# A change to a kernel

A Trainium2 kernel in raw Bass. Each change is traced through the code before it is run; then its result is given, and at the end why.

## The inputs

From the reference program:

~~~python
D_MODEL = 1024
BATCH = 1
SEQ = 1024
DEPTH = 2
GRID_W = 64
CTX_LEN = 256
HEAD_DIM = 64
Q_BLOCK = 128
WINDOW = 128
ROPE_THETA = 10000.0
RMS_EPS = 1e-6
GN_EPS = 64e-5
N_EVEN = (DEPTH + 1) // 2
N_ODD = DEPTH // 2
A_HEADS = D_MODEL // (2 * HEAD_DIM)
A_KV_HEADS = A_HEADS // 4
B_HEADS = D_MODEL // (2 * HEAD_DIM)
B_LORA = 64
A_WIDTH = A_HEADS * HEAD_DIM
A_KV_WIDTH = A_KV_HEADS * HEAD_DIM
B_WIDTH = B_HEADS * HEAD_DIM
B_PROJ = 3 * B_WIDTH + 4 * B_LORA
EVEN_IN = A_WIDTH + 2 * A_KV_WIDTH + B_PROJ + A_WIDTH + B_WIDTH
EVEN_MIX = A_WIDTH + B_WIDTH
C_HEADS = D_MODEL // HEAD_DIM
C_KV_HEADS = C_HEADS // 4
C_WIDTH = C_HEADS * HEAD_DIM
C_KV_WIDTH = C_KV_HEADS * HEAD_DIM
ODD_IN = C_WIDTH + 2 * C_KV_WIDTH + C_WIDTH
kernel_name = 'hybrid_dit_gqa_rwkv7_swa_prefix'
_drawn_inputs = setup_inputs
def setup_inputs(seed: int = 0) -> dict:
    key = jax.random.key(seed)
    ks = jax.random.split(key, 27)
    f32 = jnp.float32
    D = D_MODEL
    def nrm(k, shape, s):
        return jax.random.normal(k, shape, f32) * s
    return {
        'x': nrm(ks[0], (BATCH, SEQ, D), 1.0),
        'c': nrm(ks[1], (BATCH, D), 1.0),
        'ctx': nrm(ks[2], (BATCH, CTX_LEN, D), 1.0),
        'c_ctx': nrm(ks[3], (D,), 1.0),
        'w_mod': nrm(ks[4], (DEPTH, D, 3 * D), 0.5 * D ** -0.5),
        'b_mod': nrm(ks[5], (DEPTH, 3 * D), 0.01),
        'g_pre': 1.0 + nrm(ks[6], (DEPTH, D), 0.05),
        'g_post': 1.0 + nrm(ks[7], (DEPTH, D), 0.05),
        'w_in_even': nrm(ks[8], (N_EVEN, D, EVEN_IN), D ** -0.5),
        'w_out_even': nrm(ks[9], (N_EVEN, EVEN_MIX, D), EVEN_MIX ** -0.5),
        'qn_a': 1.0 + nrm(ks[10], (N_EVEN, HEAD_DIM), 0.05),
        'kn_a': 1.0 + nrm(ks[11], (N_EVEN, HEAD_DIM), 0.05),
        'mu_b': jax.random.uniform(ks[12], (N_EVEN, B_PROJ), f32, 0.1, 0.9),
        'w0_b': nrm(ks[13], (N_EVEN, 2, B_WIDTH), 0.5),
        'w2_b': nrm(ks[14], (N_EVEN, 2, B_LORA, B_WIDTH), B_LORA ** -0.5),
        'a0_b': nrm(ks[15], (N_EVEN, 2, B_WIDTH), 0.5),
        'a2_b': nrm(ks[16], (N_EVEN, 2, B_LORA, B_WIDTH), B_LORA ** -0.5),
        'kk_b': 0.85 + nrm(ks[17], (N_EVEN, B_WIDTH), 0.05),
        'ka_b': 1.0 + nrm(ks[18], (N_EVEN, B_WIDTH), 0.05),
        'rk_b': nrm(ks[19], (N_EVEN, B_HEADS, HEAD_DIM), 0.1),
        'gn_w_b': 1.0 + nrm(ks[20], (N_EVEN, B_WIDTH), 0.05),
        'gn_b_b': nrm(ks[21], (N_EVEN, B_WIDTH), 0.01),
        'w_in_odd': nrm(ks[22], (N_ODD, D, ODD_IN), D ** -0.5),
        'w_out_odd': nrm(ks[23], (N_ODD, C_WIDTH, D), C_WIDTH ** -0.5),
        'qn_c': 1.0 + nrm(ks[24], (N_ODD, HEAD_DIM), 0.05),
        'kn_c': 1.0 + nrm(ks[25], (N_ODD, HEAD_DIM), 0.05),
        'sink_c': nrm(ks[26], (N_ODD, C_HEADS), 0.5),
    }
def setup_inputs(seed=0):
    import zlib
    import numpy as np
    out = dict(_drawn_inputs(seed))
    spreads = {}
    factors = {'g_post': 2.842,
     'qn_a': 8.0,
     'kn_a': 8.0,
     'kk_b': 6.764,
     'ka_b': 2.721,
     'gn_w_b': 4.337,
     'gn_b_b': 8.0,
     'qn_c': 8.0,
     'kn_c': 8.0,
     'sink_c': 8.0}
    for name, (base, spread) in spreads.items():
        noise = np.random.default_rng([zlib.crc32(name.encode()), seed]).standard_normal(out[name].shape)
        drawn = base * np.exp(spread * noise) if base else spread * noise
        out[name] = __import__('jax').numpy.asarray(drawn.astype(out[name].dtype))
    for name, factor in factors.items():
        out[name] = (out[name] * factor).astype(out[name].dtype)
    return out
~~~

## The kernel

This version passes the check below. Parts that the changes do not touch are left out, as marked.

~~~python
from contextlib import ExitStack
import numpy as np
import concourse.bass as bass
from concourse import mybir
F32 = mybir.dt.float32
F32R = mybir.dt.float32r
ALU = mybir.AluOpType
ACT = mybir.ActivationFunctionType
AX = mybir.AxisListType.X
AXS = mybir.AxisListType.XY
P = 128
D = 1024
SEQ = 1024
CTX = 256
TOK = SEQ + CTX
NT = TOK // P
# ... lines 17 to 19 left out
HD = 64
# ... lines 21 to 33 left out
R = 4
# ... lines 35 to 50 left out
def constant_tables():
    p = np.arange(P)
    s, t = p[:, None], p[None, :]
    parts = [np.eye(P), ((s // HD) == (t // HD)) * 1.0]
# ... lines 55 to 59 left out
    parts.append(np.vstack([np.eye(HD)] * 2))
# ... lines 61 to 64 left out
    parts += [sel.reshape(P, -1), np.ones((P, P))]
# ... lines 66 to 130 left out
        loaded, sig, silu, stored = st.sems("loaded", "sig", "silu", "stored")
# ... lines 132 to 183 left out
def projected(nc, name, l, src_x, src_ctx, g_pre, mod, w, jobs, gains, consts, mu=None):
# ... lines 185 to 212 left out
    with Stage(nc, name) as st:
# ... lines 214 to 218 left out
        ident = st.sb("ident", [P, P])
# ... lines 220 to 245 left out
        (loaded, gp_in, readied, gained, squared, rooted, inverted, scaled, shifted, turned, high, low, w_high, w_low, summed,
         taken, sig, gated, v_turned, v_moved) = st.sems(
            "loaded", "gp_in", "readied", "gained", "squared", "rooted", "inverted", "scaled", "shifted", "turned", "high",
# ... lines 249 to 285 left out
        with nc.Block() as block:
            @block.sync
            def _(sp):
# ... lines 289 to 298 left out
                sp.dma_start(gp, g_pre[l:l + 1, :].to_broadcast([P, D])).then_inc(gp_in, 16)
                for r in range(2):
                    sp.dma_start(gain[:, r], mod[l, r:r + 1, D:2 * D].to_broadcast([P, D])).then_inc(gp_in, 16)
                    sp.dma_start(shift[:, r], mod[l, r:r + 1, 0:D].to_broadcast([P, D])).then_inc(gp_in, 16)
                load_x(1)
                load_x(2)
                sp.dma_start(ident[:], consts[:, C_ID:C_ID + P]).then_inc(loaded, 16)
# ... lines 306 to 325 left out
            def _(act):
# ... lines 327 to 337 left out
                def keep_high(t):
                    act.wait_ge(turned, t + 1)
# ... lines 340 to 400 left out
            def _(pool):
# ... lines 402 to 405 left out
                def add(t):
                    pool.wait_ge(scaled, t + 1)
                    pool.tensor_tensor(xn[:, t % NX], xn[:, t % NX], shift[:, which_of(t)], ALU.add).then_inc(shifted, 1)
# ... lines 409 to 485 left out
            def _(dve):
# ... lines 487 to 490 left out
                def first(t):
# ... lines 492 to 497 left out
                    if t >= NX:
                        dve.wait_ge(turned, t - NX + 1)
# ... lines 500 to 594 left out
            def _(pe):
                pe.wait_ge(loaded, 128)
                def turn(t):
                    pe.wait_ge(shifted, t + 1)
                    if t >= 2:
                        pe.wait_ge(low, t - 1)
                    for k in range(KC):
                        last = pe.transpose(tr[t % 2][:, k, :], xn[:, t % NX, k * P:(k + 1) * P], ident[:])
                    last.then_inc(turned, 1)
# ... lines 604 to 625 left out
                def turn_back(u):
# ... lines 627 to 631 left out
                    for c in range(n // P):
                        last = pe.transpose(vt[:, c * P:(c + 1) * P], xs[:, xs_rank[u] % 2, c * P:(c + 1) * P], ident[:])
# ... lines 634 to 644 left out
def decayed_streams(nc, rkvz, w0, w2, a0, a2, k_k, k_a, r_k, consts, streams, wcs, vtok, bonus):
    SPANS = ((0, 512), (512, 512), (1024, 256))
    with Stage(nc, "decay") as st:
        ones = st.sb("ones", [P, P])
        ident = st.sb("ident", [P, P])
# ... lines 650 to 661 left out
        sig, rate, cum, before, e_in, e_to, e_from = (
            st.sb(n, [P, TOK]) for n in ("sig", "rate", "cum", "before", "e_in", "e_to", "e_from"))
# ... lines 664 to 670 left out
        loaded, ready, zin, tanhed = st.sems("loaded", "ready", "zin", "tanhed")
# ... lines 672 to 674 left out
        names = ("squared", "even_in", "odd_in", "even_read", "odd_read", "clamped", "inverted", "unit",
                 "rated", "summed", "shifted", "exp_in", "exp_to", "exp_from", "r_done", "a_done", "mixed", "km_done",
                 "k_done", "b_made", "b_done", "totals", "out_stored", "bon_sum", "bon_done", "bon_stored",
                 "sig_used", "v_stored", "tot_stored")
        S = {n: st.sem(n) for n in names}
        with nc.Block() as block:
            @block.sync
            def _(sp):
                sp.dma_start(ones[:], consts[:, C_ONES:C_ONES + P]).then_inc(loaded, 16)
                sp.dma_start(ident[:], consts[:, C_ID:C_ID + P]).then_inc(loaded, 16)
# ... lines 685 to 702 left out
            def _(act):
# ... lines 704 to 706 left out
                def step(i, s, b):
# ... lines 708 to 713 left out
                    for d in range(2):
# ... lines 715 to 726 left out
                        act.wait_ge(S["shifted"], n + 1)
# ... lines 728 to 770 left out
            def _(dve):
# ... lines 772 to 774 left out
                def step(i, s, b):
# ... lines 776 to 783 left out
                    for d in range(2):
# ... lines 785 to 794 left out
                        dve.tensor_tensor(before[:], cum[:], rate[:], ALU.subtract).then_inc(S["shifted"], 1)
# ... lines 796 to 823 left out
            def _(pe):
# ... lines 825 to 830 left out
                def step(i, s, b):
                    pe.wait_ge(S["squared"], b + 1)
                    pe.wait_ge(S["even_read"], b * 3)
                    spans(even, ones[:], sq).then_inc(S["even_in"], 1)
# ... lines 835 to 842 left out
                    for t in range(NT):
                        last = pe.transpose(odd[:, t * P:(t + 1) * P], rkv[:, s, 2, t * P:(t + 1) * P], ident[:])
                    last.then_inc(S["odd_in"], 1)
                two_slots(pe, PAIRS, step)
def chunked_scan(nc, streams, wcs, vtok, consts, ydir):
# ... lines 848 to 850 left out
    with Stage(nc, "scan") as st:
        ident = st.sb("ident", [P, P])
        eye = st.sb("eye", [P, HD])
# ... lines 854 to 858 left out
        V = [st.sb(f"V{s}", [P, 2, 2 * P]) for s in range(6)]
# ... lines 860 to 877 left out
        (turned, turn_read, gram_in, gram_read, shifted, diagonal, started, off_done, av_in, av_read, x0_in, x0_read,
         p_in, p_read, eq_in, eq_read, z_in, state_new, out_read) = st.sems(
            "turned", "turn_read", "gram_in", "gram_read", "shifted", "diagonal", "started", "off_done", "av_in", "av_read",
# ... lines 881 to 899 left out
        with nc.Block() as block:
            @block.sync
            def _(sp):
# ... lines 903 to 907 left out
                def load_values(j):
                    s, r = j % 6, j % 2
                    for d in range(2):
                        sp.dma_start(V[s][:, d], vtok[tile(j, d) * P:(tile(j, d) + 1) * P, 2 * r * P:2 * (r + 1) * P]
# ... lines 912 to 927 left out
                sp.dma_start(ident[:], consts[:, C_ID:C_ID + P]).then_inc(ident_in, 16)
# ... lines 929 to 932 left out
                sp.dma_start(eye[:], consts[:, C_SUM:C_SUM + HD]).then_inc(masks_in, 16)
# ... lines 934 to 936 left out
                for s in range(2):
                    for c in range(2):
                        for h in range(2):
                            for d in range(2):
                                u = unit(h, d, 0)
                                sp.dma_start(RI[s][half_of(c), u:u + 2, half_of(1 - c)],
                                             consts[0:HD, C_ID:C_ID + HD][:, None, :].to_broadcast([HD, 2, HD])).then_inc(eyes_in, 16)
# ... lines 944 to 970 left out
            def _(pool):
                pool.wait_ge(masks_in, 48)
                def masks(j):
                    s = j % 2
                    triangles = LA[s][:, :, 0, :]
                    pool.wait_ge(shifted, j + 1)
                    if j >= 1:
                        pool.wait_ge(started, j)
                    pool.tensor_tensor(DG[:], LB[:], lmask[:, 0:1, :].to_broadcast([P, NU, HD]), ALU.mult).then_inc(diagonal, 1)
# ... lines 980 to 982 left out
                    pool.tensor_tensor(XT[j % 3][:], eye[:, None, :].to_broadcast([P, NU, HD]), DG[:],
                                       ALU.subtract).then_inc(started, 1)
                    for k in range(LEVELS):
                        if j >= 2:
                            pool.wait_ge(y_in[s], climbed(j - 2, LEVELS, k + 1))
                        pool.tensor_tensor(off[s][:, k], triangles, lmask[:, k + 1:k + 2, :].to_broadcast([P, NU, HD]),
# ... lines 989 to 992 left out
            def _(act):
                def turned_out(j, f):
                    src = gram[:, f % 2].rearrange("p (q h k) -> p h q k", q=4, h=2)
                    act.wait_ge(turned, 3 * j + f + 1)
# ... lines 997 to 1007 left out
                def shift(j):
# ... lines 1009 to 1013 left out
                    last.then_inc(shifted, 1)
# ... lines 1015 to 1069 left out
            def _(dve):
                dve.wait_ge(masks_in, 48)
                def masked_gram(j, d):
# ... lines 1073 to 1078 left out
                    for c in range(2):
                        dve.tensor_tensor(reads[half_of(c), :, 4 * d:4 * d + 4, half_of(c)], seen[half_of(c), :, :, 0],
                                          gmask[half_of(c), d, 0][:, None, None, :].to_broadcast([HD, 2, 4, HD]), ALU.mult)
                    dve.tensor_tensor(LA[s][:].rearrange("p (h q) b n -> p h (q b) n", h=2)[:, :, 4 * d:4 * d + 4], seen[:, :, :, 1],
                                      gmask[:, d, 1][:, None, None, :].to_broadcast([P, 2, 4, HD]), ALU.mult).then_inc(gram_read, 1)
# ... lines 1084 to 1101 left out
                def read(j, x):
# ... lines 1103 to 1106 left out
                    for d in range(2):
                        half = half_of(1 - (x ^ d))
                        decays = wend[half, d, r, :, :, tile(j, d)].rearrange("p h g -> p (h g)")
                        last = dve.tensor_tensor(state[half, d, r], sums[d][half, x],
                                                 decays[:, :, None].to_broadcast([HD, 4, HD]), ALU.mult)
# ... lines 1112 to 1137 left out
            def _(pe):
                def values_of(j, u, half):
                    h, d, g = u // 4, u // 2 % 2, u % 2
                    return V[j % 6][half, d, (g * 2 + h) * HD:(g * 2 + h + 1) * HD]
                def pairs():
                    return [(u, c) for u in range(NU) for c in range(2)]
                def turn(j, f):
# ... lines 1145 to 1152 left out
                    for q in range(4):
                        last = pe.transpose(gram[:, f % 2, q * P:(q + 1) * P], L[s][:, q // 2, q % 2, (f + 1) * P:(f + 2) * P], ident[:])
                    last.then_inc(turned, 1)
# ... lines 1156 to 1170 left out
                def first(j):
# ... lines 1172 to 1175 left out
                    for u, c in pairs():
                        last = pe.matmul(small[s][half_of(c), u, :], XT[j % 3][half_of(1 - c), u, :], eye[half_of(1 - c), :],
# ... lines 1178 to 1265 left out
                            if j is not None:
                                last = eq_one(j, 1, u, c)
                        for v in range(2 * u, 2 * u + 2):
                            for c in range(2):
                                if other is not None:
                                    last_av = av_one(other, v, c)
                    if j is not None:
                        last.then_inc(eq_in, 1)
                    if other is not None:
                        last_av.then_inc(av_in, 1)
                def z(j, x):
                    s, r = j % 2, j % 2
                    if x == 0:
                        pe.wait_ge(eq_read, 2 * j + 2)
                        if j == 0:
                            pe.wait_ge(zero_in, 16)
                    if 2 * j + x:
                        pe.wait_ge(state_new, 2 * j + x)
                        pe.wait_ge(out_read, 2 * j + x)
                    for h in range(2):
                        for g in range(2):
                            for n in range(3):
                                for d in range(2):
                                    u, half = unit(h, d, g), half_of(x ^ d)
                                    for o in range(2):
                                        to, cols = sums[d][half_of(o), x, h * 2 + g, :], half_of(o)
                                        if n == 0:
                                            pe.matmul(to, U[j % 4][half, u, 0, cols], PD[s][half, u, HD:P], start=True, stop=False)
                                        elif n == 1:
                                            pe.matmul(to, U[j % 4][half, u, 1, cols], values_of(j, u, half), start=False, stop=False)
                                        else:
                                            last = pe.matmul(to, EQ[s][half, u, cols], state[half, d, r, h * 2 + g, :],
                                                             start=False, stop=True)
                    last.then_inc(z_in, 1)
                pe.wait_ge(ident_in, 16)
                pe.wait_ge(masks_in, 48)
                def period(a, b, c, d):
                    if c is not None:
                        y_of(c, 3)
                    if a is not None:
                        turn(a, 0)
                        turn(a, 1)
                    if b is not None:
                        first(b)
                    if c is not None:
                        x_of(c, 3)
                    if a is not None:
                        turn(a, 2)
                    if b is not None:
                        y_of(b, 0)
                    if c is not None:
                        y_of(c, 4)
                    if d is not None:
                        z(d, 0)
                    if b is not None:
                        x_of(b, 0)
                    if c is not None:
                        last_level(c)
                    if a is not None:
                        grams(a, 0)
                    if b is not None:
                        y_of(b, 1)
                    if c is not None:
                        p(c)
                    if b is not None:
                        x_of(b, 1)
                    if a is not None:
                        grams(a, 1)
                    if c is not None:
                        eq_and_y(c, b, 2)
                    elif b is not None:
                        y_of(b, 2)
                    if d is not None:
                        z(d, 1)
                    if b is not None:
                        x_of(b, 2)
                    if a is not None or c is not None:
                        eq_and_av(c, a)
                under_way(pe, period)
def attention(nc, name, qst, kst, vrows, consts, orows, ngroups, units, edge=None, sink=None, prepare=None):
# ... lines 1346 to 1351 stand in the diff
    spans = [1 if len(x) < 8 else 2 for x in tiles_of]
    pieces = [R * n for n in spans]
    first_piece = [sum(pieces[:i]) for i in range(UN + 1)]
    LEAD = 3 * max(len(x) for x in tiles_of) // 2 if not window else 10
    HW = HD + 1
    def step_of(i, q):
        return base[i] - LEAD + q * len(tiles_of[i]) // pieces[i]
    def due(s):
        return [(i, q) for i in range(UN) if base[i] - LEAD <= s <= base[i] for q in range(pieces[i]) if step_of(i, q) == s]
    def after_top(s, n):
        return [i for i in range(UN) if step_of(i, pieces[i] - 1) + n == s]
    def unit_at(s):
        i = max(k for k in range(UN) if base[k] <= s)
        return i, s - base[i]
    def ends_at(s):
        return [i for i in range(UN) if base[i + 1] - 1 == s]
    with Stage(nc, name) as st:
        ident = st.sb("ident", [P, P])
        ones = st.sb("ones", [P, P])
        ones_r = st.sb("ones_r", [P, P], F32R)
        K = st.sb("K", [P, ngroups, TOK], F32R)
        KL = st.sb("KL", [P, ngroups, TOK], F32R)
        V = st.sb("V", [P, NT, ngroups, HW])
        Q = st.sb("Q", [P, NSLOT, R * P], F32R)
        QM = st.sb("QM", [P, NSLOT, R * P], F32R)
        p = st.sb("p", [P, NP_, R * P])
        top = st.sb("top", [P, NSLOT, 2, R])
        top1 = st.sb("top1", [P, NSLOT, R])
        ntop = st.sb("ntop", [P, NSLOT, R], F32R)
        shift = st.sb("shift", [P, 2, R * P], F32R)
        rinv = st.sb("rinv", [P, 2, R])
        res = st.sb("res", [P, 4, R, HD])
        if window:
            masks = st.sb("masks", [P, 2, P], F32R)
            masks_raw = st.sb("masks_raw", [P, 2, P])
            eye = st.sb("eye", [P, P], F32R)
            sinks = st.sb("sinks", [P, ngroups * R])
            sinks_up = st.sb("sinks_up", [P, ngroups * R])
            nsinks_up = st.sb("nsinks_up", [P, ngroups * R])
            sd = st.sb("sd", [P, NSLOT, R])
            se = st.sb("se", [P, NSLOT, R])
            den = st.sb("den", [P, 2, R])
        if prepare:
            w, w_hi, w_lo = prepare
            w_raw = st.sb("w_raw", [P, KC, BLK])
            w_in, w_high, w_low = st.sems("w_in", "w_high", "w_low")
        score = st.ps("score", [P, 2, 512])
        turned = [st.ps(f"turned{b}", [P, R * P]) for b in range(NTURN)]
        outs = [st.ps(f"outs{b}", [P, R * HW]) for b in range(2)]
        (loaded, rounded, sinked, scored, topped, negated, ntopped, shifted, sink_d, sink_e, spread, lowered,
         turned_in, expd, pv_done, denned, inverted, out_done) = st.sems(
            "loaded", "rounded", "sinked", "scored", "topped", "negated", "ntopped", "shifted", "sink_d",
            "sink_e", "spread", "lowered", "turned_in", "expd", "pv_done", "denned", "inverted", "out_done")
        k_in, kl_in, v_in = (st.sems(*(f"{n}{g}" for g in range(ngroups))) for n in ("k_in", "kl_in", "v_in"))
        q_in = st.sems(*(f"q_in{s}" for s in range(NSLOT)))
        stored = st.sems(*(f"stored{s}" for s in range(4)))
        NCONST = 4 if window else 2
        START = -LEAD
        with nc.Block() as block:
            @block.sync
            def _(sp):
                sp.dma_start(ident[:], consts[:, C_ID:C_ID + P]).then_inc(loaded, 16)
                sp.dma_start(ones[:], consts[0:1, C_ALL:C_ALL + P].to_broadcast([P, P])).then_inc(loaded, 16)
                def load(i):
                    u, s = units[i], i % NSLOT
                    if i >= NSLOT:
                        sp.wait_ge(turned_in, base[i - NSLOT + 1])
                    src = qst[u["tile"], u["group"]]
                    sp.dma_start(Q[:, s].bitcast(F32), src).then_inc(q_in[s], 16)
                    sp.dma_start(QM[0:HD, s].bitcast(F32), src[0:HD]).then_inc(q_in[s], 16)
                def load_group(g):
                    sp.dma_start(K[:, g].bitcast(F32), kst[:, 0, g]).then_inc(k_in[g], 16)
                    if g == 0:
                        load(0)
                        load(1)
                    sp.dma_start(KL[0:HD, g].bitcast(F32), kst[0:HD, 1, g]).then_inc(kl_in[g], 16)
                    sp.dma_start(V[:, :, g, 0:HD], vrows[:, g * HD:(g + 1) * HD].rearrange("(t p) n -> p t n", p=P)).then_inc(v_in[g], 16)
                load_group(0)
                if window:
                    sp.dma_start(masks_raw[:], edge.rearrange("a p n -> p a n")).then_inc(loaded, 16)
                    sp.dma_start(sinks[:], sink.rearrange("(a n) -> a n", a=1).to_broadcast([P, ngroups * R])
                                 ).then_inc(loaded, 16)
                for i in range(2, min(4, UN)):
                    load(i)
                for g in range(1, ngroups):
                    load_group(g)
                def finish(i):
                    u, s = units[i], i % 4
                    sp.wait_ge(out_done, i + 1)
                    sp.dma_start(orows[u["tile"] * P:(u["tile"] + 1) * P, u["group"] * R * HD:(u["group"] + 1) * R * HD],
                                 res[:, s].rearrange("p r d -> p (r d)")).then_inc(stored[s], 16)
                for i in range(UN):
                    if i + 4 < UN:
                        load(i + 4)
                    finish(i)
                for s in range(4):
# ... lines 1448 to 1468 stand in the diff
                    pool.wait_ge(w_in, b * 16 + 16)
                    pool.tensor_copy(w_hi[:, :, cols], w_raw[:]).then_inc(w_high, 1)
                    pool.wait_ge(w_high, b + 1)
                    pool.tensor_tensor(w_lo[:, :, cols], w_raw[:], w_hi[:, :, cols].bitcast(F32), ALU.subtract).then_inc(w_low, 1)
            @block.scalar
            def _(act):
                act.wait_ge(loaded, 16 * NCONST)
                def exponent(s):
                    act.wait_ge(turned_in, s + 1)
                    if s >= NP_:
                        act.wait_ge(pv_done, s - NP_ + 1)
                    act.activation(p[:, s % NP_], turned[s % NTURN][:], ACT.Exp, scale=SCALE).then_inc(expd, 1)
                def lower(i):
                    act.wait_ge(spread, i + 1)
                    act.activation(QM[HD:P, i % NSLOT], score[HD:P, 0], ACT.Copy).then_inc(lowered, 1)
                    if window:
                        act.wait_ge(sink_d, i + 1)
                        if i >= NSLOT:
                            act.wait_ge(out_done, i - NSLOT + 1)
                        act.activation(se[:, i % NSLOT], sd[:, i % NSLOT], ACT.Exp, scale=SCALE).then_inc(sink_e, 1)
                for s in range(START, total):
                    for i in after_top(s, 2):
                        lower(i)
                    if 0 <= s + 1 < total:
                        exponent(s + 1)
            @block.vector
            def _(dve):
                dve.wait_ge(loaded, 16 * NCONST)
                if window:
                    dve.tensor_scalar(sinks_up[:], sinks[:], 1.0 / SCALE, None, ALU.mult).then_inc(sinked, 1)
                    dve.tensor_scalar(nsinks_up[:], sinks[:], -1.0 / SCALE, None, ALU.mult).then_inc(sinked, 1)
                    dve.wait_ge(sinked, 2)
                def highest(i, q):
                    r, x = q // spans[i], q % spans[i]
                    n = first_piece[i] + q
                    width = len(tiles_of[i]) * P // spans[i] // 2
                    dve.wait_ge(scored, n + 1)
                    if q == 0 and i >= NSLOT:
                        dve.wait_ge(ntopped, i - NSLOT + 1)
                    dve.tensor_reduce(top[:, i % NSLOT, x, r:r + 1], score[:, :, 0:width], AXS, ALU.max).then_inc(topped, 1)
                def turn(i):
                    s, g = i % NSLOT, units[i]["group"]
                    dve.wait_ge(topped, first_piece[i + 1])
                    if i >= 2:
                        dve.wait_ge(spread, i - 1)
                    if window:
                        if i >= NSLOT:
                            dve.wait_ge(sink_d, i - NSLOT + 1)
                        dve.scalar_tensor_tensor(ntop[:, s], top[:, s, 0], -1.0, nsinks_up[:, g * R:g * R + R], ALU.mult, ALU.min
                                                 ).then_inc(ntopped, 1)
                    elif spans[i] == 1:
                        dve.tensor_scalar(ntop[:, s], top[:, s, 0], -1.0, None, ALU.mult).then_inc(ntopped, 1)
                    else:
                        dve.tensor_scalar(top1[:, s], top[:, s, 1], -1.0, None, ALU.mult).then_inc(negated, 1)
                        dve.wait_ge(negated, sum(n == 2 for n in spans[:i + 1]))
                        dve.scalar_tensor_tensor(ntop[:, s], top[:, s, 0], -1.0, top1[:, s], ALU.mult, ALU.min).then_inc(ntopped, 1)
                    dve.wait_ge(ntopped, i + 1)
                    dve.tensor_tensor(shift[:, i % 2].rearrange("p (r n) -> p r n", r=R), ident[:, None, :].to_broadcast([P, R, P]),
                                      ntop[:, s, :, None].bitcast(F32).to_broadcast([P, R, P]), ALU.mult).then_inc(shifted, 1)
                    if window:
                        if i >= NSLOT:
                            dve.wait_ge(sink_e, i - NSLOT + 1)
                        dve.tensor_tensor(sd[:, s], ntop[:, s].bitcast(F32), sinks_up[:, g * R:g * R + R], ALU.add
                                          ).then_inc(sink_d, 1)
                def finish(i):
                    out = outs[i % 2].rearrange("p (r d) -> p r d", d=HW)
                    sums = out[:, :, HD]
                    dve.wait_ge(pv_done, base[i + 1])
                    if window:
                        dve.wait_ge(sink_e, i + 1)
                        dve.tensor_tensor(den[:, i % 2], sums, se[:, i % NSLOT], ALU.add).then_inc(denned, 1)
                        dve.wait_ge(denned, i + 1)
                        sums = den[:, i % 2]
                    dve.reciprocal(rinv[:, i % 2], sums).then_inc(inverted, 1)
                    dve.wait_ge(inverted, i + 1)
                    if i >= 4:
                        dve.wait_ge(stored[i % 4], i // 4 * 16)
                    dve.tensor_tensor(res[:, i % 4], out[:, :, 0:HD], rinv[:, i % 2, :, None].to_broadcast([P, R, HD]),
                                      ALU.mult).then_inc(out_done, 1)
                for s in range(START, total + 3):
                    for i, q in due(s):
                        highest(i, q)
                    for i in after_top(s, 1):
                        turn(i)
                    for i in ends_at(s - 1):
                        finish(i)
# ... lines 1555 to 1560 stand in the diff
                        pe.wait_ge(topped, seen["topped"])
                    if seen["lowered"]:
                        pe.wait_ge(lowered, seen["lowered"])
                def measure(i, q):
                    u, s, g = units[i], i % NSLOT, units[i]["group"]
                    r, x = q // spans[i], q % spans[i]
                    width = len(tiles_of[i]) * P // spans[i] // 2
                    lhs = Q[:, s, r * P:(r + 1) * P]
                    if q == 0:
                        pe.wait_ge(k_in[g], 16)
                        pe.wait_ge(q_in[s], (i // NSLOT + 1) * 32)
                    if window:
                        kts = [kt for kt, _ in u["edges"]]
                        wide = len(kts) * P
                        step = (kts[-1] - kts[0]) if len(kts) > 1 else 1
                        edges = K[:, g].rearrange("p (t n) -> p t n", n=P)[:, kts[0]:kts[-1] + 1:step]
                        to = score[:, 0, 0:wide].rearrange("p (t n) -> p t n", n=P)
                        which = [w for _, w in u["edges"]]
                        pe.matmul(to, lhs, edges, start=True, stop=False)
                        pe.matmul(to, eye[:], masks[:, which[0]:which[-1] + 1], start=False, stop=True)
                        mid, ctx0 = u["plain"][0] * P, u["plain"][1] * P
                        pe.matmul(score[:, 0, wide:width], lhs, K[:, g, ctx0:ctx0 + width - wide], start=True, stop=True)
                        pe.matmul(score[:, 1, 0:P], lhs, K[:, g, mid:mid + P], start=True, stop=True)
                        last = pe.matmul(score[:, 1, P:width], lhs, K[:, g, ctx0 + width - wide:ctx0 + 2 * P], start=True, stop=True)
                    else:
                        for b in range(2):
                            c0 = u["plain"][0] * P + (x * 2 + b) * width
                            last = pe.matmul(score[:, b, 0:width], lhs, K[:, g, c0:c0 + width], start=True, stop=True)
                    last.then_inc(scored, 1)
                def broadcast(i):
                    pe.wait_ge(shifted, i + 1)
                    pe.matmul(score[:, 0], ones_r[:], shift[:, i % 2], start=True, stop=True).then_inc(spread, 1)
                def turn(s):
                    i, k = unit_at(s)
                    g, slot, b = units[i]["group"], i % NSLOT, s % NTURN
                    cols = slice(tiles_of[i][k] * P, (tiles_of[i][k] + 1) * P)
                    if k == 0:
                        pe.wait_ge(kl_in[g], 16)
                    if k == 0:
                        pe.wait_ge(lowered, i + 1)
                    if s >= NTURN:
                        pe.wait_ge(expd, s - NTURN + 1)
                    pe.matmul(turned[b][:], K[:, g, cols], Q[:, slot], start=True, stop=False)
                    if k < len(units[i]["edges"]):
                        which = 1 - units[i]["edges"][k][1]
                        pe.matmul(turned[b][:].rearrange("p (r n) -> p r n", r=R), eye[:],
                                  masks[:, which:which + 1].to_broadcast([P, R, P]), start=False, stop=False)
                    pe.matmul(turned[b][:], KL[:, g, cols], QM[:, slot], start=False, stop=True).then_inc(turned_in, 1)
                def meet(s):
                    i, k = unit_at(s)
                    g, n = units[i]["group"], len(tiles_of[i])
                    v = V[:, tiles_of[i][k], g]
                    if k == 0:
                        pe.wait_ge(v_in[g], 16)
                    if k == 0:
                        if i >= 2:
                            pe.wait_ge(out_done, i - 1)
                    pe.wait_ge(expd, s + 1)
                    for r in range(R):
                        last = pe.matmul(outs[i % 2][:, r * HW:(r + 1) * HW], p[:, s % NP_, r * P:(r + 1) * P], v,
                                         start=(k == 0 and r == 0), stop=(k == n - 1 and r == R - 1))
                    last.then_inc(pv_done, 1)
                seen = {"topped": 0, "lowered": 0}
                for s in range(START, total + 2):
                    if 0 <= s + AHEAD < total:
                        turn(s + AHEAD)
                    for i, q in due(s):
                        score_free(seen)
                        measure(i, q)
                        seen["topped"] = first_piece[i] + q + 1
                    for i in after_top(s, 2):
                        score_free(seen)
                        broadcast(i)
                        seen["lowered"] = i + 1
                    if 0 <= s < total:
                        meet(s)
def closing(nc, name, l, orows, gates, tiles, sides, w_hi, w_lo, consts, g_post, mod, rwkv=None):
    N = len(tiles)
    nh = 2 * BW // HD
    OW = BW if rwkv else D
    NL, NG = 4, 3
    with Stage(nc, name) as st:
        ident = st.sb("ident", [P, P])
# ... lines 1644 to 1656 left out
        (loaded, readied, gained, multiplied, turned, high, low, summed, squared, rooted, inverted, scaled, added) = st.sems(
            "loaded", "readied", "gained", "multiplied", "turned", "high", "low", "summed", "squared", "rooted", "inverted",
# ... lines 1659 to 1684 left out
        with nc.Block() as block:
            @block.sync
            def _(sp):
                def load(i):
                    t, s = tiles[i], i % NL
                    if i >= NL:
                        sp.wait_ge(turned, i - NL + 1)
# ... lines 1692 to 1706 left out
                sp.dma_start(ident[:], consts[:, C_ID:C_ID + P]).then_inc(loaded, 16)
# ... lines 1708 to 1710 left out
                if rwkv:
                    sp.dma_start(gw[:], gn_w.rearrange("(a n) -> a n", a=1).to_broadcast([P, BW])).then_inc(loaded, 16)
                    sp.dma_start(gb[:], gn_b.rearrange("(a n) -> a n", a=1).to_broadcast([P, BW])).then_inc(loaded, 16)
# ... lines 1714 to 1716 left out
                sp.dma_start(gp[:], g_post[l:l + 1, :].to_broadcast([P, D])).then_inc(gains_in, 16)
                for r in range(2):
                    sp.dma_start(gt[:, r], mod[l, r:r + 1, 2 * D:3 * D].to_broadcast([P, D])).then_inc(gains_in, 16)
# ... lines 1720 to 1773 left out
            def _(pool):
# ... lines 1775 to 1780 left out
                def bonus_of(i):
# ... lines 1782 to 1784 left out
                    pool.tensor_tensor(heads_of(v[:, s], 8), heads_of(v[:, s], 8),
                                       bsum[:, i % 2, :, None].to_broadcast([P, 8, HD]), ALU.mult).then_inc(bonused, 1)
# ... lines 1787 to 1803 left out
            def _(dve):
                def centre(i):
# ... lines 1806 to 1811 left out
                    dve.tensor_tensor(yh, yh, mean[:, i % 2, :, None].to_broadcast([P, nh, HD]), ALU.subtract).then_inc(centred, 1)
# ... lines 1813 to 1817 left out
                def readout(i):
# ... lines 1819 to 1823 left out
                    dve.tensor_tensor(yh, yh, grstd[:, i % 2, :, None].to_broadcast([P, nh, HD]), ALU.mult).then_inc(normed, 1)
# ... lines 1825 to 1831 left out
                def multiply(i):
                    s = i % NG
                    dve.wait_ge(turned, i + 1)
# ... lines 1835 to 1873 left out
            def _(pe):
# ... lines 1875 to 1882 left out
                def turn(i):
# ... lines 1884 to 1888 left out
                    for k in range(KC):
                        last = pe.transpose(tr[:, k, :], o[:, i % NL, k * P:(k + 1) * P], ident[:])
                    last.then_inc(turned, 1)
# ... lines 1892 to 1910 left out
def hybrid_layers(nc, a, out):
# ... lines 1912 to 1921 left out
    qst0, kst0 = scratch("qst0", NT, AKV, P, R * P), scratch("kst0", P, 2, AKV, TOK)
# ... lines 1923 to 1925 left out
    qst1, kst1 = scratch("qst1", NTX, CKV, P, R * P), scratch("kst1", P, 2, CKV, TOK)
# ... lines 1927 to 1932 left out
    def queries_to(qst, pair):
        g, r0 = 2 * pair // R, 2 * pair % R
# ... lines 1935 to 1979 left out
    with wh as w_hi, wl as w_lo:
        attention(nc, "window", qst1, kst1, v1, consts, oc, CKV, units1, edge=a["win"], sink=a["sink_c"][0],
# ... lines 1982 to 2004 left out
~~~

## The check

Each version is built for the chip and then run in the instruction-level simulator with its race detector on. The run must end, and the outputs must be finite and agree with the reference within bounds. A version can fail by a data race, a semaphore race, a deadlock, NaN or inf, wrong values, a read of memory that it has not written, or a refusal by the build. The simulator fills memory that was never written with NaN and refuses most reads of bytes that still belong to an earlier tile.

## Change 1, to the kernel above

~~~diff
--- before.py
+++ after.py
@@ -1346,6 +1346,7 @@
     window = edge is not None
     UN, NTURN, NP_, NSLOT = len(units), 4, 6, 6
     AHEAD = 2
+    WARM = 48
     tiles_of = [[kt for kt, _ in u["edges"]] + list(u["plain"]) for u in units]
     base = [sum(len(x) for x in tiles_of[:i]) for i in range(UN + 1)]
     total = base[UN]
@@ -1448,21 +1449,24 @@
                     sp.wait_ge(stored[s], len(range(s, UN, 4)) * 16)
             @block.gpsimd
             def _(pool):
-                pool.memset(KL[HD:P].rearrange("p g n -> p (g n)").bitcast(F32), 0.0).then_inc(rounded, 1)
-                pool.wait_ge(rounded, 1)
-                pool.memset(KL[HD:HD + 1].rearrange("p g n -> p (g n)").bitcast(F32), 1.0).then_inc(rounded, 1)
-                pool.wait_ge(rounded, 2)
                 pool.wait_ge(loaded, 16 * NCONST)
                 pool.tensor_copy(ones_r[:], ones[:]).then_inc(rounded, 1)
+                pool.wait_ge(rounded, 1)
+                pool.memset(KL[HD:P].rearrange("p g n -> p (g n)").bitcast(F32), 0.0).then_inc(rounded, 1)
+                pool.wait_ge(rounded, 2)
+                pool.memset(KL[HD:HD + 1].rearrange("p g n -> p (g n)").bitcast(F32), 1.0).then_inc(rounded, 1)
+                pool.wait_ge(rounded, 3)
+                pool.memset(V[:, :, :, HD:HW], 1.0).then_inc(rounded, 1)
                 if window:
-                    pool.wait_ge(rounded, 3)
+                    pool.wait_ge(rounded, 4)
                     pool.tensor_copy(eye[:], ident[:]).then_inc(rounded, 1)
-                    pool.wait_ge(rounded, 4)
+                    pool.wait_ge(rounded, 5)
                     pool.tensor_copy(masks[:], masks_raw[:]).then_inc(rounded, 1)
-                pool.wait_ge(rounded, 5 if window else 3)
-                pool.memset(V[:, :, :, HD:HW], 1.0).then_inc(rounded, 1)
+                pool.wait_ge(rounded, 6 if window else 4)
                 for b in range(D // BLK if prepare else 0):
                     cols = slice(b * BLK, (b + 1) * BLK)
+                    if b == 0:
+                        pool.wait_ge(out_done, 1)
                     if b >= 1:
                         pool.wait_ge(w_low, b)
                     pool.dma_start(w_raw[:], w.rearrange("(k p) n -> p k n", p=P)[:, :, cols]).then_inc(w_in, 16)
@@ -1555,6 +1559,10 @@
             @block.tensor
             def _(pe):
                 pe.wait_ge(loaded, 16 * NCONST)
+                pe.wait_ge(rounded, 1)
+                for _ in range(WARM):
+                    pe.matmul(turned[NTURN - 1][:].rearrange("p (r n) -> p r n", r=R), ones_r[:],
+                              ones_r[:, None, :].to_broadcast([P, R, P]), start=True, stop=True)
                 pe.wait_ge(rounded, 6 if window else 4)
                 def score_free(seen):
                     if seen["topped"]:
~~~

### Trace

1. The diff, hunk by hunk.
- Hunk 1 adds `WARM = 48`.
- Hunk 2 reorders the Pool prologue: `ones_r` copy first, then the two KL memsets, the V ones column, then (window) `eye` and `masks`. All count on `rounded`. It also adds `pool.wait_ge(out_done, 1)` before the first `w_raw` DMA.
- Hunk 3 adds on PE a wait `rounded >= 1` and 48 matmuls into `turned[3]`, with `ones_r` as both stationary and moving operand.

2. Pool counts. Window: ones_r 1, KL zero 2, KL one 3, V 4, eye 5, masks 6. Non-window: ones_r 1, KL zero 2, KL one 3, V 4. Each next instruction waits for the previous value: `wait_ge(rounded, 1)`, 2, 3, then 4 and 5 under window, and the final wait is 6 or 4. PE's later `pe.wait_ge(rounded, 6 if window else 4)` equals the full total in both cases. Only Pool increments `rounded`, one at a time, so value 1 can come only from the `ones_r` copy.

3. Sources of the moved copies. `ones_r` reads `ones`, `eye` reads `ident`, `masks` reads `masks_raw`; all arrive under `loaded`. NCONST is 4 with window (ident, ones, masks_raw, sinks), 2 otherwise. `pool.wait_ge(loaded, 16 * NCONST)` now precedes everything, and demands the full total, so no partial count passes. The SP queue issues these loads without waiting on Pool: `load(0)` and `load(1)` have i < NSLOT = 6, so no wait on `turned_in`. No cycle arises.

4. Do KL or V memsets now race with DMAs? The DMA writes `KL[0:HD, g]`; the memsets write rows 64 to 127. The DMA writes V columns 0:HD; the memset writes column HD. Disjoint bytes, as before. The row-64 ones overwrite the zero only after `rounded >= 2`, so their order holds. Pool start partition 64 is unchanged from the earlier text.

5. Does the `out_done` wait close a loop? Pool waits for `out_done >= 1`, incremented by DVE `finish(0)`. That needs `pv_done`, hence PE turns, exponentials and `rounded` 6 or 4, all issued by Pool before the wait. `lower(0)`, on ACT, needs `spread`; none of these waits on `w_in`, `w_high` or `w_low`. SP `finish(0)` waits for `out_done` as well, without Pool. So the wait is met. Later blocks use `w_low`. `out_done` is raised only by DVE in order, so 1 comes only from unit 0. No printed reader of `w_hi` or `w_lo` stands inside this stage.

6. Legality of the warm matmul. Output `turned[3]` is [P, 512] fp32, viewed p r n with r = 4, n = 128: 2 KiB, exactly one bank. Stationary is [128, 128] F32R. Moving is `ones_r[:, None, :].to_broadcast([P, R, P])`, 512 columns with a zero step in the middle dim. The existing `masks[:, which:which + 1].to_broadcast([P, R, P])` is the same shape and dtype as a moving operand, and `ones_r` is already stationary in `broadcast`. Both operands are F32R, matching. `ones_r` is written by Pool copy into an F32R tile, hence rounded.

7. Are the PE reads of `ones_r` ordered? `pe.wait_ge(rounded, 1)` is attached to completion of the copy. Nothing writes `ones_r` later, so no reverse hazard.

8. Does `turned[3]` collide with a reader? First real use is `turn(3)`, on PE, with `start=True`, which clears the bank's written-bits over all four quadrants and overwrites. The Trainium skill's PSUM page states that MATMULs start and complete in program order, so the 48 writes land before it. ACT reads `turned[3]` in `exponent(3)` only after `turned_in >= 4`, incremented by the last matmul of `turn(3)`, later in order. Warm matmuls carry no increment, so `turned_in`, `spread` and `scored` are undisturbed.

9. Could a previous stage's PSUM still be in use in that bank? The first warm matmul comes after `loaded` and Pool's copy. The inside of `Stage` is left out; the old first matmul (`measure` into `score`) met the same handover. Its Block begins after the previous stage's Block in the program, and the new writes are inside the same Block as the old ones. The handover code itself is not printed.

10. Repeated writes by 48 matmuls to one bank with `start=True, stop=True`: one engine, in-order, same full-array tile, so the row-tile collision does not apply. Values are 128.0, finite, and discarded.

11. Does the delayed weight load break `w_raw`? The DMA is the first writer; for b >= 1 `w_low` b protects it. `w_in` reaches 16 per block. Delay only. The stage must wait for Pool's block to finish, and Pool does end.

12. Weighing: counts balance, the new wait is satisfiable, and discarded sums are overwritten. The riskiest new access is the warm write to `turned[3]`; `start=True` in `turn(3)` and ACT's `turned_in` wait close it. The forecast is a pass.

Verdict before the run: it passes the check (chance of passing: 90 in 100).

### Result

The version passed the check.

## Why change 1 passed

A near version failed with a data race:

~~~text
RaceCondition: Serialization hazard (Pool instruction with Q7 core 4 writing SBUF partitions 64-79 then Pool instruction with Q7 core 0 writing SBUF partitions 64-79): the earlier instruction is Pool instruction #346 and engine Pool is only synchronized with Pool instructions through #345 when the current instruction issues; two Q7 cores both reading, or both writing, the same 16 SBUF partitions at the same time can corrupt data and hang the Pool engine (seen on trn2 hardware). Make the Pool engine wait for the earlier instruction's completion before it issues the current one.
Earlier instruction:
[cut]
~~~

From that version to this one (the hunks that bear on the fault; 2 others are left out):

~~~diff
--- before.py
+++ after.py
@@ -1451,12 +1451,17 @@
             def _(pool):
                 pool.wait_ge(loaded, 16 * NCONST)
-                pool.tensor_copy(ones_r[:], ones[:]).then_inc(warm, 1)
+                pool.tensor_copy(ones_r[:], ones[:]).then_inc(rounded, 1)
+                pool.wait_ge(rounded, 1)
+                pool.memset(KL[HD:P].rearrange("p g n -> p (g n)").bitcast(F32), 0.0).then_inc(rounded, 1)
+                pool.wait_ge(rounded, 2)
+                pool.memset(KL[HD:HD + 1].rearrange("p g n -> p (g n)").bitcast(F32), 1.0).then_inc(rounded, 1)
+                pool.wait_ge(rounded, 3)
+                pool.memset(V[:, :, :, HD:HW], 1.0).then_inc(rounded, 1)
                 if window:
-                    pool.tensor_copy(eye[:], ident[:])
+                    pool.wait_ge(rounded, 4)
+                    pool.tensor_copy(eye[:], ident[:]).then_inc(rounded, 1)
+                    pool.wait_ge(rounded, 5)
                     pool.tensor_copy(masks[:], masks_raw[:]).then_inc(rounded, 1)
-                pool.memset(KL[HD:P].rearrange("p g n -> p (g n)").bitcast(F32), 0.0).then_inc(zeroed, 1)
-                pool.wait_ge(zeroed, 1)
-                pool.memset(KL[HD:HD + 1].rearrange("p g n -> p (g n)").bitcast(F32), 1.0)
-                pool.memset(V[:, :, :, HD:HW], 1.0).then_inc(rounded, 1)
+                pool.wait_ge(rounded, 6 if window else 4)
                 for b in range(D // BLK if prepare else 0):
                     cols = slice(b * BLK, (b + 1) * BLK)
~~~

Where it could most easily have broken is the new Pool order: `ones_r` (operand start partition 0) is now written before `KL[HD:P]` (start 64). Counting Q7 cores from the operand's start, partitions 64-79 belong to core 4 in the first instruction and to core 0 in the second. Different bytes do not help. The rule, from the message: two cores writing the same 16 partitions need the earlier instruction's completion before the later one issues.

`pool.wait_ge(rounded, 1)` supplies it here. The change back, from `KL[HD:HD + 1]` (core 0) to the V memset (core 4), is held by `pool.wait_ge(rounded, 3)`.

The near version counted the `ones_r` copy on `warm`, which no printed Pool line awaits. Pool then ran on to the `KL[HD:P]` memset without a wait. Its message has core 4, then core 0, with synchronization only through #345. Likely #346 is the `ones_r` copy, the first Pool instruction after the `loaded` wait, and the later one is that memset; the cut message names neither, nor the stage. Its V memset also lacked a wait (not run as far as that).

The kernel before the change ran both KL memsets first and then waited `pool.wait_ge(rounded, 2)`.

On a chip. No chip run of this version is shown, and a pass in the simulator leaves that open.

The trace in hindsight. Step 2 decided it: "Each next instruction waits for the previous value" is true at every Pool instruction. Its reason was incomplete, though. Step 4 closed the memsets with "Disjoint bytes, as before" and never mapped Q7 cores at starts 0 and 64, so the waits' real duty went unnamed, and step 12 ranked `turned[3]` riskiest.

False: step 5, "No printed reader of `w_hi` or `w_lo` stands inside this stage". Pool's subtract reads `w_hi[:, :, cols].bitcast(F32)`, after `pool.wait_ge(w_high, b + 1)`; the delay stays harmless.

The counts 6 and 4, the 2 KiB bank and `turned_in >= 4` recount correctly. Step 9 rested on the unprinted `Stage`, and step 10's 128.0 on the unprinted `C_ALL`. The pass settles step 9's handover in the simulator only.

